# A change to a kernel

A Trainium2 kernel in raw Bass. Each change is traced through the code before it is run; then its result is given, and at the end why.

## The inputs

From the reference program:

~~~python
D_MODEL = 1024
BATCH = 1
SEQ = 512
DEPTH = 1
N_HEADS = 8
HEAD_DIM = 64
ATTN_WIDTH = N_HEADS * HEAD_DIM
KV_LATENT = 128
IDX_HEADS = 4
IDX_DIM = 32
TOPK_MAX = 256
Q_BLOCK = 128
ATTN_SCALE = HEAD_DIM ** -0.5
IDX_W_SCALE = (IDX_HEADS ** -0.5) * (IDX_DIM ** -0.5)
POOL_WINDOWS = (2, 4, 8, 16)
POOL_GROUPS = 4
POOL_GROUP_DIM = 128
POOL_WIDTH = POOL_GROUPS * POOL_GROUP_DIM
N_EXPERTS = 32
TOP_K = 4
D_FF = D_MODEL // 2
MOE_BLOCK = 512
SWIGLU_LIMIT = 7.0
SWIGLU_ALPHA = 1.702
RMS_EPS = 1e-6
COL_WIDTHS = (ATTN_WIDTH, KV_LATENT, IDX_HEADS * IDX_DIM, IDX_DIM, IDX_HEADS, POOL_WIDTH, D_MODEL, D_MODEL)
IN_WIDTH = sum(COL_WIDTHS)
SPLIT_OFFSETS = tuple(int(v) for v in np.cumsum(COL_WIDTHS)[:-1])
kernel_name = 'hybrid_dsa_pool_moe_adaln'
_drawn_inputs = setup_inputs
def setup_inputs(seed: int = 0) -> dict:
    key = jax.random.key(seed)
    ks = jax.random.split(key, 24)
    f32 = jnp.float32
    nrm = lambda k, shp, s: jax.random.normal(k, shp, f32) * s
    D = D_MODEL
    return {
        'x': nrm(ks[0], (BATCH, SEQ, D), 1.0),
        'c': nrm(ks[1], (BATCH, D), 1.0),
        'norm1_g': 1.0 + nrm(ks[2], (DEPTH, D), 0.05),
        'norm2_g': 1.0 + nrm(ks[3], (DEPTH, D), 0.05),
        'w_ada': nrm(ks[4], (DEPTH, D, 6 * D), 0.5 * D ** -0.5),
        'b_ada': nrm(ks[5], (DEPTH, 6 * D), 0.02),
        'w_in': nrm(ks[6], (DEPTH, D, IN_WIDTH), D ** -0.5),
        'kv_norm_g': 1.0 + nrm(ks[7], (DEPTH, KV_LATENT), 0.05),
        'w_uk': nrm(ks[8], (DEPTH, KV_LATENT, N_HEADS, HEAD_DIM), HEAD_DIM ** -0.5),
        'w_uv': nrm(ks[9], (DEPTH, KV_LATENT, N_HEADS, HEAD_DIM), KV_LATENT ** -0.5),
        'w_pool': nrm(ks[10], (DEPTH, POOL_GROUPS, POOL_GROUP_DIM, POOL_GROUP_DIM), POOL_GROUP_DIM ** -0.5),
        'pool_scale': 1.0 + nrm(ks[11], (DEPTH, POOL_WIDTH), 0.1),
        'w_a_up': nrm(ks[12], (DEPTH, ATTN_WIDTH, D), ATTN_WIDTH ** -0.5),
        'w_b_up': nrm(ks[13], (DEPTH, POOL_WIDTH, D), POOL_WIDTH ** -0.5),
        'w_out': nrm(ks[14], (DEPTH, D, D), D ** -0.5),
        'w_router': nrm(ks[15], (DEPTH, D, N_EXPERTS), D ** -0.5),
        'b_router': nrm(ks[16], (DEPTH, N_EXPERTS), 0.01),
        'w_gu': nrm(ks[17], (DEPTH, N_EXPERTS, D, 2 * D_FF), D ** -0.5),
        'b_gu': nrm(ks[18], (DEPTH, N_EXPERTS, 2 * D_FF), 0.02),
        'w_down': nrm(ks[19], (DEPTH, N_EXPERTS, D_FF, D), D_FF ** -0.5),
        'b_down': nrm(ks[20], (DEPTH, N_EXPERTS, D), 0.02),
        'final_g': 1.0 + nrm(ks[21], (D,), 0.05),
    }
def setup_inputs(seed=0):
    import zlib
    import numpy as np
    out = dict(_drawn_inputs(seed))
    spreads = {}
    factors = {'norm1_g': 2.991,
     'kv_norm_g': 4.879,
     'b_router': 11.006,
     'b_gu': 8.0,
     'b_down': 23.288,
     'norm2_g': 2.769}
    for name, (base, spread) in spreads.items():
        noise = np.random.default_rng([zlib.crc32(name.encode()), seed]).standard_normal(out[name].shape)
        drawn = base * np.exp(spread * noise) if base else spread * noise
        out[name] = __import__('jax').numpy.asarray(drawn.astype(out[name].dtype))
    for name, factor in factors.items():
        out[name] = (out[name] * factor).astype(out[name].dtype)
    return out
~~~

## The kernel

This version passes the check below. Parts that the changes do not touch are left out, as marked.

~~~python
import math
from contextlib import ExitStack
import concourse.bass as bass
from concourse import mybir
from concourse.alu_op_type import AluOpType as ALU
F32 = mybir.dt.float32
BF16 = mybir.dt.bfloat16
F32R = mybir.dt.float32r
U32 = mybir.dt.uint32
ACT = mybir.ActivationFunctionType
AX = mybir.AxisListType
P = 128
T, D = 512, 1024
C = T // P
KD = D // P
H, HD = 8, 64
# ... lines 17 to 23 left out
NE, TOPK, DFF = 32, 4, 512
KF = DFF // P
LIMIT, ALPHA, EPS = 7.0, 1.702, 1e-6
# ... lines 27 to 36 left out
HIDDEN = -1e30
NOWHERE = 4096.0
# ... lines 39 to 48 stand in the diff
          slots=SLOTS):
    ctx = ExitStack()
    with ctx:
        def sb(name, shape, dt=F32):
            return ctx.enter_context(nc.sbuf_tensor(name, shape, dt))
        def sem(name):
            return ctx.enter_context(nc.semaphore(name))
# ... lines 56 to 59 left out
        mix = sb("mix", [P, 4096])
        attn = sb("attn", [P, 5184])
        small = sb("small", [P, 2048])
# ... lines 63 to 67 left out
        maskb = sb("maskb", [P, 1280])
        icnt = sb("icnt", [P, PG, PAD])
        ident = sb("ident", [P, P])
# ... lines 71 to 95 left out
        cmax = sb("cmax", [P, 1])
# ... lines 97 to 102 stand in the diff
        parts = ExitStack()
        h_hi = parts.enter_context(nc.sbuf_tensor("h_hi", [P, KD, T], F32R))
        wb_hl = parts.enter_context(nc.sbuf_tensor("wb_hl", [P, 2, 2, KD, P], F32R))
        zo_hl = parts.enter_context(nc.sbuf_tensor("zo_hl", [P, 2, PG, T], F32R))
        parts.enter_context(nc.sbuf_tensor("parts_gap", [P, 4096], F32))
        h_lo = parts.enter_context(nc.sbuf_tensor("h_lo", [P, KD, T], F32R))
        parts.close()
# ... lines 110 to 124 stand in the diff
        qT = area_b[:, 2048:4096].rearrange("p (g t) -> p g t", g=PG)
        dT = qT
        h2 = area_a[:, :].rearrange("p (c d) -> p c d", c=C)
# ... lines 128 to 137 left out
        g2b = attn[:, 3072:4096]
# ... lines 139 to 156 left out
        first = natural[:, 0:C * slots].rearrange("p (c s) -> p c s", c=C)
# ... lines 158 to 160 left out
        OHE = 4
        LATE_GROUPS = {1: (2,), 2: (3,), 3: (4, 5), 4: (6, 7)}
# ... lines 163 to 165 left out
        b3 = maskb[0:3 * NE, 0:512].bitcast(BF16)
        braw = T3[0:3 * NE, 0:2, :].rearrange("p a t -> p (a t)")
        bres = uvp[0:3 * NE, :, :].rearrange("p a t -> p (a t)")
# ... lines 169 to 178 stand in the diff
        fgb = late[:, 2:4, :].rearrange("p a t -> p (a t)")
        def ada_piece(j):
            return w_ada[0, :, j * CH:(j + 1) * CH].rearrange("(p k) n -> p k n", k=KD)
        def in_piece(at, width):
            return w_in[0, :, at:at + width].rearrange("(k p) n -> p k n", p=P)
        PIECES = ([("a", j, ada_piece(j)) for j in range(4)]
# ... lines 185 to 194 left out
        FR = 4
        slot_of = [0, 1, 2, 3, 0, 1] + [2, 0, 1] + [2, 0, 2] + [1, 2, 1] + [2, 2] + [0] + [2, 1] + [0] + [2, 1]
        before = [None if n < FR else max(m for m in range(n) if slot_of[m] == slot_of[n])
                  for n in range(len(PIECES))]
        NFP = len(PIECES)
# ... lines 200 to 209 left out
        JOBS = ([("sv", 0, "D")]
# ... lines 211 to 252 left out
        number = {(k, i): n for n, (k, i, _) in enumerate(JOBS)}
        emptied = [sum(1 for j in JOBS[:n + 1] if j[2] == JOBS[n][2]) for n in range(len(JOBS))]
        def bank(kind, i=0):
# ... lines 256 to 265 left out
        job_done = sem("job_done")
# ... lines 267 to 271 left out
        h2_out, wt_out, y_begun = sem("h2_out"), sem("wt_out"), sem("y_begun")
# ... lines 273 to 285 left out
        up_ok, prod_ok = sem("up_ok"), sem("prod_ok")
        mask_ok, oh_ok, oh_used, idx_ok = sem("mask_ok"), sem("oh_ok"), sem("oh_used"), sem("idx_ok")
# ... lines 288 to 303 stand in the diff
        ov_tx, ov_xt, ov_gu, ov_gt, ov_th, ov_av = (sem("ov_" + n) for n in
                                                    ("tx", "xt", "gu", "gt", "th", "av"))
        ov_ta, ov_at, ov_dn, ov_y, ov_add = (sem("ov_" + n) for n in ("ta", "at", "dn", "y", "add"))
        ov_rk, ov_i1, ov_up, ov_wc = (sem("ov_" + n) for n in ("rk", "i1", "up", "wc"))
# ... lines 308 to 315 left out
        def spread(row, n=D):
            return row.rearrange("(o n) -> o n", o=1).broadcast_to([P, n])
        def up_source(e, q):
# ... lines 319 to 349 stand in the diff
        BLOCKS = [(kind, m) for kind, count in (("q", 4), ("pool", PG), ("gb", KD), ("ga", KD)) for m in range(count)]
# ... lines 351 to 361 left out
        def buffer_free(eng, kb):
            if turn_no[kb] >= 2:
# ... lines 364 to 366 left out
                else:
                    eng.wait_ge(job_done, number[kind, m] + 1)
        def up_w_block(kind, m):
            return piece("wb" if kind == "B" else "wa")[:, :, m * P:(m + 1) * P]
        def block_w(n):
# ... lines 372 to 378 stand in the diff
            sp.dma_start(cnd[:, 0, :], c[0, :].rearrange("(p k) -> p k", k=KD)).then_inc(c_in, 16)
            sp.dma_start(X[:, :, :], rows(x[0])).then_inc(x_in, 16)
            sp.dma_start(sv[0:16, :], b_ada[0, 0:2 * D].rearrange("(r n) -> r n", n=P)).then_inc(sv_in, 16)
            sp.dma_start(sv[16:24, :], norm1_g[0].rearrange("(r n) -> r n", n=P)).then_inc(sv_in, 16)
            sp.dma_start(sv[24:28, :], pool_scale[0].rearrange("(r n) -> r n", n=P)).then_inc(sv_in, 16)
            def used(n):
                kind, i, _ = PIECES[n]
# ... lines 386 to 393 left out
            for n, (kind, i, src) in enumerate(PIECES):
                if n >= FR:
                    used(before[n])
                sp.dma_start(piece(kind, i), src).then_inc(piece_in[slot_of[n]], 16)
                if n == 3:
                    sp.dma_start(kvgb[:, :], spread(kv_norm_g[0], LAT)).then_inc(kvg_in, 16)
                if n == 5:
                    sp.dma_start(wr[:, :, :], w_router[0].rearrange("(p k) n -> p k n", k=KD)).then_inc(wr_in, 16)
                    sp.dma_start(br[:, :], b_router[0].rearrange("(e o) -> e o", o=1)).then_inc(wr_in, 16)
# ... lines 403 to 465 stand in the diff
            for ch in range(C):
                sp.wait_ge(res_ok, ch + 1)
                sp.dma_start(rows(out[0])[:, ch, :], res[:, ch, :]).then_inc(out_done, 16)
            sp.wait_ge(out_done, 16 * C)
        @block.gpsimd
        def _(pool):
# ... lines 472 to 644 left out
        def _(act):
# ... lines 646 to 739 left out
            for g in range(NGR):
# ... lines 741 to 760 left out
                if g == 0:
                    for i in range(PG):
                        nc.scalar.activation(zT[:, i, :], job("z", i), ACT.Copy,
                                             scale=svT[:, 24 + i:25 + i]).then_inc(by_act, 1)
# ... lines 765 to 774 left out
            act.wait_ge(job_done, number["B", KD - 1] + 1)
# ... lines 776 to 778 left out
            for m in range(KD):
                src = job("ga", m)
                if m >= 2:
                    act.wait_ge(by_vec, emptied[number["A", m - 2]])
# ... lines 783 to 801 stand in the diff
                buffer_free(act, ("merged", k))
                nc.scalar.activation(merged_part(k, 0), mT[:, k, :], ACT.Copy)
                nc.scalar.activation(w_out_part(k, 0), piece("wo", 0)[:, k, :], ACT.Copy).then_inc(o_hi_ok, 1)
            def h2T_copy(ch):
                for half in range(2):
                    nc.scalar.activation(h2T[:, 4 * half:4 * half + 4, ch * P:(ch + 1) * P],
                                         job("h2T", 2 * ch + half).rearrange("p (k t) -> p k t", k=4),
                                         ACT.Copy).then_inc(by_act, 1)
# ... lines 810 to 824 left out
            logits(C - 1)
# ... lines 826 to 892 stand in the diff
            for ch in range(C):
                act.wait_ge(x2_ok, ch + 1)
                link(nc.scalar.activation(res[:, ch, :], Yin[:, ch, :], ACT.Square, accum_out=ss4[:, ch:ch + 1]))
# ... lines 896 to 898 left out
        def _(dve):
# ... lines 900 to 980 left out
                v.tensor_tensor(row, job("row", j)[32 * r:32 * r + 1, :], row, ALU.add).then_inc(by_vec, 1)
# ... lines 982 to 1051 left out
            for m in range(KD):
# ... lines 1053 to 1059 left out
                dve.wait_ge(by_act, emptied[number["ga", m]])
# ... lines 1061 to 1064 left out
                    up_low("A", m + 1)
            for k in range(1, KD):
# ... lines 1067 to 1081 stand in the diff
                dve.wait_ge(ss3_ok, ch + 1)
# ... lines 1083 to 1087 left out
            def x1_half(ch, half):
                b_ = job("out", 2 * ch + half)
                sl = slice(half * CH, (half + 1) * CH)
# ... lines 1091 to 1127 left out
            link(v.scalar_tensor_tensor(out=rankm[:, :, :], in0=b_[:, 0:C * NE].rearrange("p (c e) -> p c e", c=C),
                                        scalar=1.0, in1=mask[:, :, :], op0=ALU.add, op1=ALU.mult))
# ... lines 1130 to 1156 stand in the diff
                link(v.tensor_scalar(ixa[:, 1, lo:lo + n], b_[:, :, 0], float(P), None, ALU.mult))
                link(v.tensor_tensor(ixa[:, 1, lo:lo + n], b_[:, :, 1], ixa[:, 1, lo:lo + n], ALU.add))
# ... lines 1159 to 1167 left out
            v.tensor_tensor(first, iota[:, 0:slots].rearrange("p (a s) -> p a s", a=1).broadcast_to([P, C, slots]),
# ... lines 1169 to 1214 stand in the diff
            expert(4, 0, groups=LATE_GROUPS[4])
# ... lines 1216 to 1230 left out
                                       None, ALU.is_equal)
# ... lines 1232 to 1239 stand in the diff
                with dve.Fori(0, OVER) as r:
# ... lines 1241 to 1243 left out
                    with dve.Fori(0, NE) as e:
# ... lines 1245 to 1253 left out
                        v.tensor_scalar(ixa[:, 1, 0:1], b_[:, 0:1], float(P), None, ALU.mult).then_inc(ov_i1, 1)
                        dve.wait_ge(ov_i1, n * 2 + 1)
# ... lines 1256 to 1270 stand in the diff
                link(v.reciprocal(rstd4[:, ch:ch + 1], ss4[:, ch:ch + 1]))
                v.scalar_tensor_tensor(out=res[:, ch, :], in0=Yin[:, ch, :], scalar=rstd4[:, ch:ch + 1], in1=fgb,
                                       op0=ALU.mult, op1=ALU.mult).then_inc(res_ok, 1)
            for ch in range(C):
                dve.wait_ge(y_in[ch], 16)
                dve.wait_ge(yb_done, ch + 1)
                v.tensor_tensor(Yin[:, ch, :].rearrange("p (a n) -> p a n", a=2), ps[:, 2 * ch:2 * ch + 2, :],
                                Yin[:, ch, :].rearrange("p (a n) -> p a n", a=2), ALU.add).then_inc(x2_ok, 1)
# ... lines 1279 to 1283 left out
        def _(pe):
            mm = nc.tensor.matmul
# ... lines 1286 to 1305 left out
            for i in range(8):
# ... lines 1307 to 1309 left out
                for k in range(4):
                    at = (4 * half + k) * P
# ... lines 1312 to 1449 left out
            def h2_turn(ch):
                pe.wait_ge(h2_ok, ch + 1)
                for half in range(2):
                    b_ = start("h2T", 2 * ch + half)
                    for k in range(4):
                        at = (4 * half + k) * P
# ... lines 1456 to 1498 left out
            def turn_rows(b, done):
                for k in range(KD):
# ... lines 1501 to 1529 stand in the diff
                    pe.wait_ge(idx_ok, 2)
                for e in range(g * OHE, (g + 1) * OHE):
                    b_ = bank("ix", min(g, 1))
                    at = 3 * (e if g == 0 else e - OHE)
# ... lines 1534 to 1543 left out
            last.then_inc(tx_done, 1)
# ... lines 1545 to 1610 stand in the diff
                    with pe.Fori(0, NE) as e:
# ... lines 1612 to 1616 left out
                        pe.wait_ge(ov_xg, n * 16 + 16)
# ... lines 1618 to 1628 stand in the diff
            pe.wait_ge(onehot_ok, 1)
            pe.wait_ge(y_ok, NE)
# ... lines 1631 to 1653 left out
~~~

## The check

Each version is built for the chip and then run in the instruction-level simulator with its race detector on. The run must end, and the outputs must be finite and agree with the reference within bounds. A version can fail by a data race, a semaphore race, a deadlock, NaN or inf, wrong values, a read of memory that it has not written, or a refusal by the build. The simulator fills memory that was never written with NaN and refuses most reads of bytes that still belong to an earlier tile.

## Change 1, to the kernel above

~~~diff
--- before.py
+++ after.py
@@ -39,10 +39,10 @@
 SLOTS = 96
 HX = D + NE
 CH = 512
-HK = KD // 2
-KFR = 2
-NG = 4
-SEQ = KD + KFR
+SA, SB = 64, SLOTS - 64
+NH = 16
+RUN = 8
+PER = 6
 SIG_MAX = 1.0 / (1.0 + math.exp(-ALPHA * LIMIT))
 def trunk(nc, x, c, norm1_g, norm2_g, w_ada, b_ada, w_in, kv_norm_g, w_uk, w_uv, w_pool, pool_scale,
           w_a_up, w_b_up, w_out, w_router, b_router, w_gu, b_gu, w_down, b_down, final_g, out,
@@ -97,6 +97,7 @@
         cmaxi = sb("cmaxi", [P, 1], U32)
         sel3 = sb("sel3", [3 * NE, NE], BF16)
         WC = sb("WC", [P, 2])
+        chosen = sb("chosen", [3 * NE, 2], BF16)
         iug = sb("iug", [P, 2], U32)
         ius = sb("ius", [P, 2], U32)
         ps = ctx.enter_context(nc.psum_tensor("ps", [P, 8, CH], F32))
@@ -110,15 +111,9 @@
         X = sb("X", [P, C, D])
         ring3 = sb("ring3", [P, 4096])
         ring = [ring012[:, 0, :], ring012[:, 1, :], ring012[:, 2, :], ring3[:, :]]
-        early = ExitStack()
-        hT = early.enter_context(nc.sbuf_tensor("hT", [P, KD, T], F32))
-        area_b = early.enter_context(nc.sbuf_tensor("area_b", [P, 4096], F32))
-        area_a = early.enter_context(nc.sbuf_tensor("area_a", [P, 4096], F32))
-        early.close()
-        late = sb("late", [P, 4, T])
-        xhl = sb("xhl", [P, 2, KD, slots], F32R)
-        ahl = sb("ahl", [P, 2, KFR, slots], F32R)
-        whl = sb("whl", [P, NG, 2, D], F32R)
+        hT = sb("hT", [P, KD, T])
+        area_b = sb("area_b", [P, 4096])
+        area_a = sb("area_a", [P, 4096])
         q_latT = hT
         xn = area_a[:, :].rearrange("p (c d) -> p c d", c=C)
         zT = area_b[:, 0:2048].rearrange("p (g t) -> p g t", g=PG)
@@ -169,10 +164,13 @@
         XG = apad[:, :, :].rearrange("p g t -> p (g t)").rearrange("p (b d) -> p b d", b=2)
         xgT = mix[:, 0:KD * slots].rearrange("p (k s) -> p k s", k=KD)
         Y = mix[:, 1024:3072].rearrange("p (b d) -> p b d", b=2)
-        up1 = mix[0:slots, 3584:4096]
-        th = attn[0:slots, 512:1024]
-        av = attn[0:slots, 1024:1536]
-        actT = attn[:, 1536:1536 + KF * slots].rearrange("p (k s) -> p k s", k=KF)
+        up1, th, av = (t.rearrange("p (c q) -> p c q", c=3) for t in
+                       (mix[:, 3584:3584 + 3 * P], attn[:, 512:512 + 3 * P], attn[:, 1024:1024 + 3 * P]))
+        actT = attn[:, 1536:1536 + 3 * P].rearrange("p (c s) -> p c s", c=3)
+        by_chunk = ps[:, 0:2, :].rearrange("p b n -> p (b n)")[:, 0:6 * P].rearrange("p (c u q) -> p c u q", c=3, u=2)
+        gates, ups = by_chunk[:, :, 0, :], by_chunk[:, :, 1, :]
+        b3_of = maskb[0:3 * NE, 0:512].bitcast(BF16).rearrange("p (u g c q) -> p g c u q", u=2, g=2, c=2)
+        late = small[:, :].rearrange("p (a t) -> p a t", a=4)
         combine = late[:, 0, :]
         place31 = late[0:slots, 1, 0:C]
         bdn = Y[P - NE:P, 1, :]
@@ -288,16 +286,13 @@
         b3_ok = sem("b3_ok")
         act_chain, dve_chain, pool_chain = sem("act_chain"), sem("dve_chain"), sem("pool_chain")
         xg_in = [sem("xg_in0"), sem("xg_in1")]
-        up_in = [[sem(f"up_in{p_}_{q}") for q in range(4)] for p_ in range(2)]
-        down_in = [sem("down_in0"), sem("down_in1")]
+        half_in = [sem(f"half_in{i}") for i in range(NH)]
+        half_used = sem("half_used")
         tx_done = sem("tx_done")
         first_ok = sem("first_ok")
         th_ok, av_ok = sem("th_ok"), sem("av_ok")
-        hi_ok, lo_ok = sem("hi_ok"), sem("lo_ok")
-        granule_used = sem("granule_used")
-        xh_ok, xl_ok = sem("xh_ok"), sem("xl_ok")
-        ta_done, actT_ok, dn_done, y_ok = sem("ta_done"), sem("actT_ok"), sem("dn_done"), sem("y_ok")
-        ah_ok, al_ok = sem("ah_ok"), sem("al_ok")
+        xg_ok = sem("xg_ok")
+        ta_done, actT_ok, y_ok = sem("ta_done"), sem("actT_ok"), sem("y_ok")
         y_added = sem("y_added")
         ov_go, ov_w, ov_oh, ov_ix, ov_idx, ov_xg = (sem("ov_" + n) for n in
                                                     ("go", "w", "oh", "ix", "idx", "xg"))
@@ -319,31 +314,19 @@
             gu = w_gu[0, bass.ds(e, 1), :, :].rearrange("a (p k) n -> p (a k n)", k=KD)
             return gu[:, q * PAIR:(q + 1) * PAIR]
         def down_source(e, q):
-            dn = w_down[0, bass.ds(e, 1), :, :].rearrange("a (p k) n -> p (a k n)", k=KF)
-            return dn[:, q * PAIR:(q + 1) * PAIR]
+            dn = w_down[0, bass.ds(e, 1), :, :].rearrange("a (k p) n -> p (a k) n", k=KF)
+            return dn[:, 2 * q:2 * q + 2, :]
         PAIR = 2 * D
-        up_home = [[ring[slot_of[NFP - 3]], ring[FR - 1]], [ring[slot_of[NFP - 2]], ring[slot_of[NFP - 1]]]]
-        down_home = X[:, :, :].rearrange("p c d -> p (c d)")
-        Yin = up_home[0][0].rearrange("p (c d) -> p c d", c=C)
-        res = up_home[1][0].rearrange("p (c d) -> p c d", c=C)
-        def up_half(parity, q):
-            return up_home[parity][q // 2][:, (q % 2) * PAIR:(q % 2 + 1) * PAIR]
-        def down_half(q):
-            return down_home[:, q * PAIR:(q + 1) * PAIR]
-        def up_at(e, i):
-            return i if isinstance(e, int) and e == 0 else e * SEQ - KFR + i
-        def down_at(e, i):
-            if isinstance(e, int) and e == NE - 1:
-                return NE * SEQ - KFR + i
-            return e * SEQ + SEQ - KFR + KD + i
-        def up_buffer(e, parity, i):
-            return up_at(e if isinstance(e, int) else 2 + parity, i) % NG
-        def down_buffer(e, parity, i):
-            return down_at(e if isinstance(e, int) else 2 + parity, i) % NG
-        def gu_part(parity, i):
-            return up_half(parity, i // 2)[:, (i % 2) * D:(i % 2 + 1) * D]
-        def down_part(i):
-            return down_half(i // 2)[:, (i % 2) * D:(i % 2 + 1) * D]
+        homes = [area_b[:, :], ring[slot_of[NFP - 3]], ring3[:, :], ring[slot_of[NFP - 2]], ring[slot_of[NFP - 1]],
+                 hT[:, :, :].rearrange("p k t -> p (k t)"), X[:, :, :].rearrange("p c d -> p (c d)"), area_a[:, :]]
+        Yin = homes[0].rearrange("p (c d) -> p c d", c=C)
+        res = homes[1].rearrange("p (c d) -> p c d", c=C)
+        def half_home(n):
+            return homes[n % NH // 2][:, (n % 2) * PAIR:(n % 2 + 1) * PAIR]
+        def up_no(e, q):
+            return q if isinstance(e, int) and e == 0 else e * PER - 2 + q
+        def down_no(e, q):
+            return e * PER + (4 if isinstance(e, int) and e == NE - 1 else 8) + q
         def front_came(eng, kind, i=0):
             n = place[kind, i]
             eng.wait_ge(piece_in[slot_of[n]], 16 * (slot_of[:n + 1].count(slot_of[n])))
@@ -372,7 +355,7 @@
             kind, m = BLOCKS[n]
             return piece(kind, m // 4)[:, :, (m % 4) * P:(m % 4 + 1) * P]
         def turned(b):
-            return ps[:, b, :].rearrange("p (k s) -> p k s", k=4)[:, :, 0:slots]
+            return ps[:, b:b + 2, :].rearrange("p b (k s) -> p (b k) s", k=4)[:, :, 0:slots]
         block = ctx.enter_context(nc.Block())
         @block.sync
         def _(sp):
@@ -403,63 +386,59 @@
             sp.wait_ge(job_done, number["ga", KD - 1] + 1)
             for ch in range(C):
                 sp.dma_start(X[:, ch, :], rows(x[0])[:, ch, :]).then_inc(x_back[ch], 16)
-            def load_up(e, parity, q):
-                sp.dma_start(up_half(parity, q), up_source(e, q)).then_inc(up_in[parity][q], 16)
-            def load_down(e, q):
-                sp.dma_start(down_half(q), down_source(e, q)).then_inc(down_in[q], 16)
+            def load_up(e, q, n):
+                sp.dma_start(half_home(n), up_source(e, q)).then_inc(half_in[n % NH], 16)
+            def load_down(e, q, n):
+                sp.dma_start(half_home(n).rearrange("p (k n) -> p k n", k=2), down_source(e, q)).then_inc(half_in[n % NH], 16)
+            load_up(0, 0, 0)
+            load_up(0, 1, 1)
             used(NFP - 3)
-            load_up(0, 0, 0)
-            load_up(0, 0, 1)
+            load_up(0, 2, 2)
+            load_up(0, 3, 3)
             sp.wait_ge(job_done, number["out", 2 * C - 2] + 1)
-            load_up(0, 0, 2)
-            load_up(0, 0, 3)
-            load_up(1, 1, 0)
-            load_up(1, 1, 1)
+            for q in range(4):
+                load_up(1, q, 4 + q)
             used(NFP - 1)
-            load_up(1, 1, 2)
-            load_up(1, 1, 3)
+            load_down(0, 0, 8)
+            load_down(0, 1, 9)
+            sp.wait_ge(job_done, number["rout", C - 1] + 1)
+            load_up(2, 0, 10)
+            load_up(2, 1, 11)
             sp.wait_ge(y_begun, 16 * C)
-            load_down(0, 0)
-            load_down(0, 1)
-            sp.wait_ge(job_done, number["rout", C - 1] + 1)
+            load_up(2, 2, 12)
+            load_up(2, 3, 13)
+            sp.wait_ge(tx_done, 1)
+            sp.wait_ge(h2_out, 16 * C)
+            load_down(1, 0, 14)
+            load_down(1, 1, 15)
             sp.dma_start(bdn, b_down[0]).then_inc(bd_in, 16)
             sp.dma_start(fgb, spread(final_g)).then_inc(fg_in, 16)
-            def up_split(e, i):
-                sp.wait_ge(lo_ok, up_at(e, i) + 1)
-            def refill(e, b, this=True, next_=True):
-                for q in (2, 3):
-                    up_split(e, 2 * q + 1)
-                    if this:
-                        load_up(e + 2, b, q)
-                sp.wait_ge(lo_ok, down_at(e - 1, KFR - 1) + 1)
-                load_down(e, 0)
-                if next_:
-                    for q in (0, 1):
-                        up_split(e + 1, 2 * q + 1)
-                        load_up(e + 3, 1 - b, q)
-                sp.wait_ge(dn_done, e)
-                load_down(e, 1)
-            for q in range(4):
-                up_split(0, 2 * q + 1)
-                load_up(2, 0, q)
+            def refill(e, r):
+                for q in range(4):
+                    sp.wait_ge(half_used, up_no(e, q) - NH + 1)
+                    load_up(e, q, r * PER - 2 + q)
+                for q in range(2):
+                    sp.wait_ge(half_used, down_no(e - 1, q) - NH + 1)
+                    load_down(e - 1, q, r * PER + 2 + q)
+            for e in range(3, RUN):
+                refill(e, e)
+            with sp.Fori(1, NE // RUN - 1) as i:
+                for r in range(RUN):
+                    refill(i * RUN + r, r)
+            for e in range(NE - RUN, NE):
+                refill(e, e)
             for q in range(2):
-                up_split(1, 2 * q + 1)
-                load_up(3, 1, q)
-            with sp.Fori(0, NE // 2 - 2) as i:
-                refill(i * 2 + 1, 1)
-                refill(i * 2 + 2, 0)
-            refill(NE - 3, 1, next_=False)
-            refill(NE - 2, 0, this=False, next_=False)
-            refill(NE - 1, 1, this=False, next_=False)
+                sp.wait_ge(half_used, down_no(NE - 1, q) - NH + 1)
+                load_down(NE - 1, q, down_no(NE - 1, q))
             most = sp.value_load(cmaxi[0:1, 0:1], min_val=0, max_val=T)
             with sp.If(most > slots):
                 with sp.Fori(0, OVER) as r:
                     with sp.Fori(0, NE) as e:
                         sp.wait_ge(ov_go, r * NE + e + 1)
                         for q in range(4):
-                            sp.dma_start(up_half(0, q), up_source(e, q)).then_inc(ov_w, 16)
+                            sp.dma_start(half_home(q), up_source(e, q)).then_inc(ov_w, 16)
                         for q in range(2):
-                            sp.dma_start(down_half(q), down_source(e, q)).then_inc(ov_w, 16)
+                            sp.dma_start(half_home(4 + q).rearrange("p (k n) -> p k n", k=2), down_source(e, q)).then_inc(ov_w, 16)
             sp.wait_ge(moe_done, 1)
             for ch in range(C):
                 sp.dma_start(Yin[:, ch, :], rows(y_dram)[:, ch, :]).then_inc(y_in[ch], 16)
@@ -783,19 +762,6 @@
                 nc.scalar.activation(relu[:, m % 2, :], src, ACT.Tanh, scale=0.5).then_inc(by_act, 1)
                 up_high("A", m)
                 block_high(block_no["ga", m] + 2)
-            def hi_part(n, buf, part):
-                if not isinstance(n, int) or n >= NG:
-                    act.wait_ge(granule_used, n - NG + 1)
-                nc.scalar.activation(whl[:, buf, 0, :], part, ACT.Copy).then_inc(hi_ok, 1)
-            def up_high_parts(e, parity, lo, hi, half_e):
-                for i in range(lo, hi):
-                    if i % 2 == 0:
-                        act.wait_ge(up_in[parity][i // 2], half_e * 16 + 16)
-                    hi_part(up_at(e, i), up_buffer(e, parity, i), gu_part(parity, i))
-            def down_high_parts(e, parity):
-                act.wait_ge(down_in[0], e * 16 + 16)
-                for i in range(KFR):
-                    hi_part(down_at(e, i), down_buffer(e, parity, i), down_part(i))
             for k in range(KD):
                 front_came(act, "wo", 0)
                 act.wait_ge(by_vec, emptied[number["A", k]])
@@ -826,67 +792,55 @@
             act.wait_ge(nm_ok, 1)
             for ch in range(C):
                 nc.scalar.activation(ex[:, ch, :], lg[:, ch, 0:NE], ACT.Exp, bias=nm1[:, ch:ch + 1]).then_inc(ex_ok, 1)
-            up_high_parts(0, 0, 0, 2, 0)
-            def xgT_copy(ok):
-                nc.scalar.activation(xgT[:, 0:4, :], turned(4), ACT.Copy)
-                nc.scalar.activation(xgT[:, 4:8, :], turned(5), ACT.Copy).then_inc(ok, 1)
-            def rows_high(e):
+            def rows_copy(e, b):
                 act.wait_ge(tx_done, e + 1)
-                nc.scalar.activation(xhl[:, 0, 0:4, :], turned(4), ACT.Copy)
-                nc.scalar.activation(xhl[:, 0, 4:8, :], turned(5), ACT.Copy).then_inc(xh_ok, 1)
+                nc.scalar.activation(chosen[:, b:b + 1], sel3[:, bass.ds(e, 1)], ACT.Copy)
+                nc.scalar.activation(xgT[:, :, :], turned(4), ACT.Copy).then_inc(xg_ok, 1)
             def gate_sigmoid(e):
-                act.wait_ge(granule_used, up_at(e, KD))
-                nc.scalar.activation(th, ps[0:slots, 0, :], ACT.Sigmoid, scale=ALPHA).then_inc(th_ok, 1)
+                act.wait_ge(half_used, up_no(e, 3) + 1)
+                nc.scalar.activation(th, gates, ACT.Sigmoid, scale=ALPHA).then_inc(th_ok, 1)
             def token_weights(e, b):
                 nc.scalar.activation(WC[0:slots, b:b + 1], XG[0:slots, b, bass.ds(e + D, 1)], ACT.Copy).then_inc(wc_ok, 1)
+            def turned_act():
+                return ps[:, 6, 0:3 * P].rearrange("p (c s) -> p c s", c=3)
             def actT_copy(e):
                 act.wait_ge(ta_done, e + 1)
-                nc.scalar.activation(actT[:, KFR:KF, :], turned(6)[:, KFR:KF, :], ACT.Copy).then_inc(actT_ok, 1)
-                nc.scalar.activation(ahl[:, 0, :, :], turned(6)[:, 0:KFR, :], ACT.Copy).then_inc(ah_ok, 1)
-            def expert(e, b, half_e, last=False):
-                up_high_parts(e, b, HK, KD, half_e)
-                down_high_parts(e - 1, 1 - b)
-                if not last:
-                    up_high_parts(e + 1, 1 - b, 0, 2, half_e + b)
+                nc.scalar.activation(actT, turned_act(), ACT.Copy).then_inc(actT_ok, 1)
+            def expert(e, b, last=False):
                 gate_sigmoid(e)
                 if not last:
-                    rows_high(e + 1)
-                    up_high_parts(e + 1, 1 - b, 2, HK, half_e + b)
+                    rows_copy(e + 1, 1 - b)
                 actT_copy(e)
                 if not last:
                     act.wait_ge(y_ok, e)
                     token_weights(e + 1, 1 - b)
-            rows_high(0)
-            act.wait_ge(h2_out, 16 * C)
-            up_high_parts(0, 0, 2, KD, 0)
+            rows_copy(0, 0)
             act.wait_ge(xg_in[0], 16)
             token_weights(0, 0)
-            up_high_parts(1, 1, 0, 2, 0)
             gate_sigmoid(0)
-            rows_high(1)
+            rows_copy(1, 1)
             token_weights(1, 1)
-            up_high_parts(1, 1, 2, HK, 0)
             actT_copy(0)
-            expert(1, 1, 0)
-            expert(2, 0, 1)
+            expert(1, 1)
+            expert(2, 0)
             with act.Fori(1, NE // 2 - 1) as i:
-                expert(i * 2 + 1, 1, i)
-                expert(i * 2 + 2, 0, i + 1)
+                expert(i * 2 + 1, 1)
+                expert(i * 2 + 2, 0)
             act.wait_ge(wtT_done, 1)
             nc.scalar.activation(combine[P - NE:P, :], ps[P - NE:P, 7, :], ACT.Copy).then_inc(wtT_ok, 1)
-            expert(NE - 1, 1, NE // 2 - 1, last=True)
-            down_high_parts(NE - 1, 1)
+            expert(NE - 1, 1, last=True)
             most = act.value_load(cmaxi[0:1, 0:1], min_val=0, max_val=T)
             with act.If(most > slots):
                 with act.Fori(0, OVER) as r:
                     with act.Fori(0, NE) as e:
                         n = r * NE + e
                         act.wait_ge(ov_tx, n + 1)
-                        xgT_copy(ov_xt)
-                        act.wait_ge(ov_gu, n * 2 + 1)
-                        nc.scalar.activation(th, ps[0:slots, 0, :], ACT.Sigmoid, scale=ALPHA).then_inc(ov_th, 1)
+                        nc.scalar.activation(chosen[:, 0:1], sel3[:, bass.ds(e, 1)], ACT.Copy)
+                        nc.scalar.activation(xgT[:, :, :], turned(4), ACT.Copy).then_inc(ov_xt, 1)
+                        act.wait_ge(ov_gu, n + 1)
+                        nc.scalar.activation(th, gates, ACT.Sigmoid, scale=ALPHA).then_inc(ov_th, 1)
                         act.wait_ge(ov_ta, n + 1)
-                        nc.scalar.activation(actT[:, :, :], turned(6), ACT.Copy).then_inc(ov_at, 1)
+                        nc.scalar.activation(actT, turned_act(), ACT.Copy).then_inc(ov_at, 1)
                         nc.scalar.activation(WC[0:slots, 0:1], XG[0:slots, 0, bass.ds(e + D, 1)], ACT.Copy).then_inc(ov_wc, 1)
             act.wait_ge(ss_ok, 1)
             link(nc.scalar.activation(ss4[:, 0:1], eps, ACT.Sqrt))
@@ -1067,15 +1021,6 @@
                 merged_low(k)
             dve.wait_ge(rows_in, 64)
             link(v.scalar_tensor_tensor(out=A2b, in0=A2b, scalar=1.0, in1=n2b, op0=ALU.add, op1=ALU.mult))
-            def lo_part(n, buf, part):
-                dve.wait_ge(hi_ok, n + 1)
-                v.tensor_tensor(whl[:, buf, 1, :], part, whl[:, buf, 0, :], ALU.subtract).then_inc(lo_ok, 1)
-            def up_low_parts(e, parity, lo, hi):
-                for i in range(lo, hi):
-                    lo_part(up_at(e, i), up_buffer(e, parity, i), gu_part(parity, i))
-            def down_low_parts(e, parity):
-                for i in range(KFR):
-                    lo_part(down_at(e, i), down_buffer(e, parity, i), down_part(i))
             def by_k(row):
                 return row.rearrange("p (q k) -> p k q", k=KD)
             def h2_rows(ch):
@@ -1130,27 +1075,16 @@
             v.tensor_copy(cmaxi[:, :], cmax[:, :])
             v.tensor_scalar(rankm[:, :, :], rankm[:, :, :], -1.0, None, ALU.add).then_inc(by_vec, 1)
             dve.wait_ge(by_vec, emptied[number["rank", 0]])
-            def rows_low(e):
-                dve.wait_ge(xh_ok, e + 1)
-                for half in range(2):
-                    ks = slice(4 * half, 4 * half + 4)
-                    last = v.tensor_tensor(xhl[:, 1, ks, :], turned(4 + half), xhl[:, 0, ks, :], ALU.subtract)
-                last.then_inc(xl_ok, 1)
-            def act_low(e):
-                dve.wait_ge(ah_ok, e + 1)
-                v.tensor_tensor(ahl[:, 1, :, :], turned(6)[:, 0:KFR, :], ahl[:, 0, :, :], ALU.subtract).then_inc(al_ok, 1)
-            def by_f(row):
-                return row.rearrange("s (q k) -> s k q", k=KF)
             def activate(up_done, th_done, gate, prod, done, n):
                 dve.wait_ge(*up_done)
-                v.tensor_scalar(up1, ps[0:slots, 1, :], LIMIT + 1.0, 1.0 - LIMIT, ALU.min, ALU.max).then_inc(gate, 1)
+                dve.wait_ge(*th_done)
+                v.tensor_scalar(up1, ups, LIMIT + 1.0, 1.0 - LIMIT, ALU.min, ALU.max).then_inc(gate, 1)
                 dve.wait_ge(gate, n)
-                dve.wait_ge(*th_done)
                 v.scalar_tensor_tensor(out=up1, in0=th, scalar=SIG_MAX, in1=up1, op0=ALU.min,
                                        op1=ALU.mult).then_inc(prod, 1)
                 dve.wait_ge(prod, n)
-                v.scalar_tensor_tensor(out=av.rearrange("s (k q) -> s k q", k=KF), in0=by_f(ps[0:slots, 0, :]),
-                                       scalar=LIMIT, in1=by_f(up1), op0=ALU.min, op1=ALU.mult).then_inc(done, 1)
+                v.scalar_tensor_tensor(out=av, in0=gates, scalar=LIMIT, in1=up1, op0=ALU.min,
+                                       op1=ALU.mult).then_inc(done, 1)
             def token_rows(b_, lo, n):
                 b_ = b_[:, 0:3 * n].rearrange("p (e a) -> p e a", a=3)
                 v.tensor_scalar(ixa[:, 0, lo:lo + n], b_[:, :, 2], -NOWHERE, NOWHERE, ALU.mult, ALU.add)
@@ -1169,46 +1103,37 @@
                             rankm[:, :, 0:1].broadcast_to([P, C, slots]), ALU.is_equal).then_inc(first_ok, 1)
             one_hot(0)
             token_softmax()
-            up_low_parts(0, 0, 0, 2)
             one_hot(1)
-            rows_low(0)
             dve.wait_ge(oh_used, 1)
             token_rows(bank("ix", 0), 0, OHE).then_inc(idx_ok, 1)
-            up_low_parts(0, 0, 2, KD)
             dve.wait_ge(oh_used, 2)
             token_rows(bank("ix", 1), OHE, OHE).then_inc(idx_ok, 1)
+            def weigh(b, done):
+                for g in range(2):
+                    sl = slice(g * CH, (g + 1) * CH)
+                    v.scalar_tensor_tensor(out=Y[0:SA, b, sl], in0=ps[SA * g:SA * (g + 1), 2, :], scalar=WC[0:SA, b:b + 1],
+                                           in1=g2b[0:SA, sl], op0=ALU.mult, op1=ALU.mult)
+                for j in range(4):
+                    sl = slice(j * 2 * P, (j + 1) * 2 * P)
+                    last = v.scalar_tensor_tensor(out=Y[SA:slots, b, sl], in0=ps[SB * j:SB * (j + 1), 3, 0:2 * P],
+                                                  scalar=WC[SA:slots, b:b + 1], in1=g2b[SA:slots, sl],
+                                                  op0=ALU.mult, op1=ALU.mult)
+                last.then_inc(done, 1)
             def weighted(e, b, reused=True):
-                dve.wait_ge(dn_done, e + 1)
+                dve.wait_ge(half_used, down_no(e, 1) + 1)
                 dve.wait_ge(wc_ok, e + 1)
                 if reused:
                     dve.wait_ge(y_added, e * 16 - 16)
-                for half in range(2):
-                    sl = slice(half * CH, (half + 1) * CH)
-                    last = v.scalar_tensor_tensor(out=Y[0:slots, b, sl], in0=ps[0:slots, 2 + half, :],
-                                                  scalar=WC[0:slots, b:b + 1], in1=g2b[0:slots, sl],
-                                                  op0=ALU.mult, op1=ALU.mult)
-                last.then_inc(y_ok, 1)
+                weigh(b, y_ok)
             def gated(e):
-                activate((granule_used, up_at(e, KD)), (th_ok, e + 1), up_ok, prod_ok, av_ok, e + 1)
-            def expert(e, b, reused=True, last=False, groups=()):
-                up_low_parts(e, b, HK, KD)
-                down_low_parts(e - 1, 1 - b)
+                activate((half_used, up_no(e, 3) + 1), (th_ok, e + 1), up_ok, prod_ok, av_ok, e + 1)
+            def expert(e, b, reused=True, groups=()):
                 for g in groups:
                     one_hot(g)
-                if not last:
-                    up_low_parts(e + 1, 1 - b, 0, 2)
                 gated(e)
-                if not last:
-                    rows_low(e + 1)
-                    up_low_parts(e + 1, 1 - b, 2, HK)
                 weighted(e - 1, 1 - b, reused)
-                act_low(e)
             dve.wait_ge(g2_in, 16)
-            up_low_parts(1, 1, 0, 2)
             gated(0)
-            rows_low(1)
-            up_low_parts(1, 1, 2, HK)
-            act_low(0)
             expert(1, 1, reused=False, groups=LATE_GROUPS[1])
             expert(2, 0, reused=False, groups=LATE_GROUPS[2])
             expert(3, 1, groups=LATE_GROUPS[3])
@@ -1232,8 +1157,7 @@
             last.then_inc(onehot_ok, 1)
             dve.wait_ge(bd_in, 16)
             v.tensor_tensor(bdn, bdn, g2b[P - NE:P, :], ALU.mult).then_inc(bd_ok, 1)
-            expert(NE - 1, 1, last=True)
-            down_low_parts(NE - 1, 1)
+            expert(NE - 1, 1)
             weighted(NE - 1, 1)
             most = dve.value_load(cmaxi[0:1, 0:1], min_val=0, max_val=T)
             with dve.If(most > slots):
@@ -1256,15 +1180,10 @@
                         v.tensor_tensor(ixa[:, 1, 0:1], b_[:, 1:2], ixa[:, 1, 0:1], ALU.add).then_inc(ov_i1, 1)
                         dve.wait_ge(ov_i1, n * 2 + 2)
                         v.tensor_tensor(iug[:, 0:1], ixa[:, 0, 0:1], ixa[:, 1, 0:1], ALU.add).then_inc(ov_idx, 1)
-                        activate((ov_gu, n * 2 + 2), (ov_th, n + 1), ov_up, ov_gt, ov_av, n + 1)
+                        activate((ov_gu, n + 1), (ov_th, n + 1), ov_up, ov_gt, ov_av, n + 1)
                         dve.wait_ge(ov_wc, n + 1)
                         dve.wait_ge(ov_dn, n + 1)
-                        for half in range(2):
-                            sl = slice(half * CH, (half + 1) * CH)
-                            last = v.scalar_tensor_tensor(out=Y[0:slots, 0, sl], in0=ps[0:slots, 2 + half, :],
-                                                          scalar=WC[0:slots, 0:1], in1=g2b[0:slots, sl],
-                                                          op0=ALU.mult, op1=ALU.mult)
-                        last.then_inc(ov_y, 1)
+                        weigh(0, ov_y)
             dve.wait_ge(fg_in, 16)
             def result(ch):
                 dve.wait_ge(ss4_ok, ch + 1)
@@ -1501,29 +1420,50 @@
                     last = nc.tensor.transpose(ps[:, 4 + k // 4, (k % 4) * P:(k % 4) * P + slots],
                                                XG[0:slots, b, k * P:(k + 1) * P], ident[0:slots, 0:slots])
                 last.then_inc(done, 1)
-            def biases(e, half):
+            def biases(b):
                 pe.wait_ge(b3_ok, 1)
-                mm(ps[0:slots, half, :], sel3[:, bass.ds(e, 1)].broadcast_to([3 * NE, slots]), b3[:, half * CH:(half + 1) * CH],
-                   start=True, stop=False)
-            def up_whole(e, done):
-                for half in range(2):
-                    biases(e, half)
-                    for k in range(KD):
-                        last = mm(ps[0:slots, half, :], xgT[:, k, :], gu_part(0, k)[:, half * CH:(half + 1) * CH], start=False,
-                                  stop=(k == KD - 1))
-                    last.then_inc(done, 1)
-            def up_parts(e, parity, lo, hi):
-                if lo == 0:
-                    for half in range(2):
-                        biases(e, half)
-                for k in range(lo, hi):
-                    pe.wait_ge(lo_ok, up_at(e, k) + 1)
-                    at = up_buffer(e, parity, k)
-                    for a, b in ((0, 0), (0, 1), (1, 0)):
-                        for half in range(2):
-                            last = mm(ps[0:slots, half, :], xhl[:, a, k, :], whl[:, at, b, half * CH:(half + 1) * CH],
-                                      start=False, stop=(k == KD - 1 and a == 1))
-                    last.then_inc(granule_used, 1)
+                for g in range(2):
+                    mm(ps[SA * g:SA * (g + 1), 0, :], chosen[:, b:b + 1].broadcast_to([3 * NE, SA]), b3_of[:, g, :, :, :],
+                       start=True, stop=False, tile_position=(0, SA * g))
+                for j in range(4):
+                    mm(ps[SB * j:SB * (j + 1), 1, 0:2 * P], chosen[:, b:b + 1].broadcast_to([3 * NE, SB]),
+                       b3_of[:, j // 2, j % 2, :, :], start=True, stop=False, tile_position=(0, SB * j))
+            def up_pair(q, w):
+                w = w.rearrange("p (k u g c q) -> p k g c u q", k=2, u=2, g=2, c=2)
+                for i in range(2):
+                    k = 2 * q + i
+                    for g in range(2):
+                        mm(ps[SA * g:SA * (g + 1), 0, :], xgT[:, k, 0:SA], w[:, i, g, :, :, :], start=False,
+                           stop=(k == KD - 1), tile_position=(0, SA * g))
+                    for j in range(4):
+                        last = mm(ps[SB * j:SB * (j + 1), 1, 0:2 * P], xgT[:, k, SA:slots], w[:, i, j // 2, j % 2, :, :],
+                                  start=False, stop=(k == KD - 1), tile_position=(0, SB * j))
+                return last
+            def down_pair(q, w):
+                w = w.rearrange("p (k n) -> p k n", k=2)
+                for i in range(2):
+                    k = 2 * q + i
+                    for g in range(2):
+                        mm(ps[SA * g:SA * (g + 1), 2, :], actT[:, k % 2, SA * (k // 2):SA * (k // 2) + SA],
+                           w[:, i, g * CH:(g + 1) * CH], start=(k == 0), stop=(k == KF - 1), tile_position=(0, SA * g))
+                    for j in range(4):
+                        last = mm(ps[SB * j:SB * (j + 1), 3, 0:2 * P], actT[:, 2, SB * k:SB * (k + 1)],
+                                  w[:, i, 2 * P * j:2 * P * (j + 1)], start=(k == 0), stop=(k == KF - 1),
+                                  tile_position=(0, SB * j))
+                return last
+            def came(n, rounds):
+                pe.wait_ge(half_in[n % NH], rounds * 48 + n // NH * 16 + 16)
+            def up(e, r, rounds=0):
+                biases(r % 2)
+                for q in range(4):
+                    n = q if isinstance(e, int) and e == 0 else r * PER - 2 + q
+                    came(n, rounds)
+                    up_pair(q, half_home(n)).then_inc(half_used, 1)
+            def down(e, r, rounds=0):
+                for q in range(2):
+                    n = down_no(e, q) if isinstance(e, int) else r * PER + 8 + q
+                    came(n, rounds)
+                    down_pair(q, half_home(n)).then_inc(half_used, 1)
             def places(g):
                 pe.wait_ge(oh_ok, g + 1)
                 if g == 2:
@@ -1545,66 +1485,44 @@
             places(0)
             start("ix", 1)
             places(1)
-            pe.wait_ge(xl_ok, 1)
-            up_parts(0, 0, 0, KD)
+            pe.wait_ge(xg_ok, 1)
+            up(0, 0)
             def turn_act(done):
-                for k in range(KF):
-                    last = nc.tensor.transpose(ps[:, 6, k * P:k * P + slots], av[:, k * P:(k + 1) * P],
-                                               ident[0:slots, 0:slots])
+                for c in range(3):
+                    last = nc.tensor.transpose(ps[:, 6, c * P:(c + 1) * P], av[:, c, :], ident[:, :])
                 last.then_inc(done, 1)
-            def down(done):
-                for half in range(2):
-                    for k in range(KF):
-                        last = mm(ps[0:slots, 2 + half, :], actT[:, k, :], down_part(k)[:, half * CH:(half + 1) * CH],
-                                  start=(k == 0), stop=(k == KF - 1))
-                last.then_inc(done, 1)
-            def down_parts(e, parity):
-                pe.wait_ge(actT_ok, e + 1)
-                pe.wait_ge(al_ok, e + 1)
-                for i in range(KFR):
-                    pe.wait_ge(lo_ok, down_at(e, i) + 1)
-                    at = down_buffer(e, parity, i)
-                    for a, b in ((0, 0), (0, 1), (1, 0)):
-                        for half in range(2):
-                            last = mm(ps[0:slots, 2 + half, :], ahl[:, a, i, :], whl[:, at, b, half * CH:(half + 1) * CH],
-                                      start=(i == 0 and a + b == 0), stop=False)
-                    last.then_inc(granule_used, 1)
-                pe.wait_ge(down_in[1], e * 16 + 16)
-                for k in range(KFR, KF):
-                    for half in range(2):
-                        last = mm(ps[0:slots, 2 + half, :], actT[:, k, :], down_part(k)[:, half * CH:(half + 1) * CH],
-                                  start=False, stop=(k == KF - 1))
-                last.then_inc(dn_done, 1)
-            def expert(e, b, half_e, first=False, last=False, groups=()):
+            def expert(e, b, half_e, r, rounds=0, groups=(), first=False, last=False):
                 if not first:
-                    pe.wait_ge(xl_ok, e + 1)
-                    up_parts(e, b, 0, KD)
+                    pe.wait_ge(xg_ok, e + 1)
+                    up(e, r, rounds)
                 if not last:
                     pe.wait_ge(xg_in[1 - b], (half_e + b) * 16 + 16)
                     turn_rows(1 - b, tx_done)
                 for g in groups:
                     places(g)
                 if not first:
+                    pe.wait_ge(actT_ok, e)
                     if not isinstance(e, int) or e > 1:
                         pe.wait_ge(y_ok, e - 1)
-                    down_parts(e - 1, 1 - b)
+                    down(e - 1, r - 1, rounds)
                 pe.wait_ge(av_ok, e + 1)
                 turn_act(ta_done)
-            expert(0, 0, 0, first=True)
-            for e in range(1, 6):
-                expert(e, e % 2, e // 2, groups=LATE_GROUPS.get(e, ()))
-            with pe.Fori(3, NE // 2 - 1) as i:
-                expert(i * 2, 0, i)
-                expert(i * 2 + 1, 1, i)
-            expert(NE - 2, 0, NE // 2 - 1)
+            for e in range(RUN):
+                expert(e, e % 2, e // 2, e, groups=LATE_GROUPS.get(e, ()), first=(e == 0))
+            with pe.Fori(1, NE // RUN - 1) as i:
+                for r in range(RUN):
+                    expert(i * RUN + r, r % 2, i * (RUN // 2) + r // 2, r, i)
+            for e in range(NE - RUN, NE - 1):
+                expert(e, e % 2, e // 2, e)
             pe.wait_ge(wt_ok, 1)
             for ch in range(C):
                 last = mm(ps[P - NE:P, 7, ch * P:(ch + 1) * P], wts[:, ch, :], ident[:, :], start=True, stop=True,
                           tile_position=(0, P - NE))
             last.then_inc(wtT_done, 1)
-            expert(NE - 1, 1, NE // 2 - 1, last=True)
+            expert(NE - 1, 1, NE // 2 - 1, NE - 1, last=True)
+            pe.wait_ge(actT_ok, NE)
             pe.wait_ge(y_ok, NE - 1)
-            down_parts(NE - 1, 1)
+            down(NE - 1, NE - 1)
             most = pe.value_load(cmaxi[0:1, 0:1], min_val=0, max_val=T)
             with pe.If(most > slots):
                 with pe.Fori(0, OVER) as r:
@@ -1618,11 +1536,16 @@
                         turn_rows(0, ov_tx)
                         pe.wait_ge(ov_xt, n + 1)
                         pe.wait_ge(ov_w, n * 96 + 96)
-                        up_whole(e, ov_gu)
+                        biases(0)
+                        for q in range(4):
+                            last = up_pair(q, half_home(q))
+                        last.then_inc(ov_gu, 1)
                         pe.wait_ge(ov_av, n + 1)
                         turn_act(ov_ta)
                         pe.wait_ge(ov_at, n + 1)
-                        down(ov_dn)
+                        for q in range(2):
+                            last = down_pair(q, half_home(4 + q))
+                        last.then_inc(ov_dn, 1)
                 pe.wait_ge(ov_y, OVER * NE)
             pe.wait_ge(wtT_ok, 1)
             pe.wait_ge(bd_ok, 1)
~~~

### Trace

1. Hunks in order.
 - Constants: `SA, SB = 64, 32`, `NH = 16`, `RUN = 8`, `PER = 6`.
 - `chosen` is a new [96, 2] bf16 tile.
 - `hT`, `area_b`, `area_a` become permanent. The late `xhl`, `ahl`, `whl` go, and `late` moves into `small`.
 - `up1`, `th`, `av`, `actT` become [P, 3, 128]. `gates` and `ups` view banks 0-1.
 - Semaphores: `half_in[16]`, `half_used` and `xg_ok` replace the split ones.
 - Weights: eight `homes`, 16 halves, with numbering `up_no`/`down_no`. `turned` spans two banks.
 - SP: new load order and `refill`.
 - ACT: splits dropped, `rows_copy` and `chosen` added.
 - DVE: splits dropped, `weigh` added, wait order changed in `activate`.
 - PE: column-tiled `biases`, `up_pair`, `down_pair`; loops of 8 experts. The overflow path follows.

2. Space. The old scoped peak was `hT`+`area_b`+`area_a` = 3 × 16384 = 49152 bytes; the late set was 8192+6144+1536+32768 = 48640. The new permanent set is 49152, plus a few bytes for `chosen`. Growth over the old peak is tiny. Semaphores: 18 removed (8+2+8), 18 added.

3. Half numbering against PE order. PE issues up(0) as 0-3, up(1) as 4-7, down(0) as 8-9, up(2) as 10-13, down(1) as 14-15. `up_no(e)` = 6e-2+q gives 4 and 10; `down_no(e)` = 6e+8+q gives 8 and 14. At the end up(31) = 184-187, down(30) = 188-189, and `down_no(31)` = 6·31+4 = 190. The total is 192, so every count matches.

4. Arrival waits. `came` waits `rounds * 48 + n // NH * 16 + 16`. For e=8 (i=1, r=0), n=-2: -2 % 16 = 14, -2 // 16 = -1, so the wait is 48. The true number is 46, the third load of half 14, so 48 is right. Down there has n = -6+8 = 2 against true 50: wait 64, the fourth load of half 2. For e=24, static, n=142: half 14, wait 144, the ninth load. `down(e-1, r-1)` takes the integer branch in static trips. These close.

5. Refills. `refill(3, 3)` loads n=16 after `half_used` ≥ 16-16+1 = 1, so half 0 has been read. Down(2) is n=20, and `down_no(2)-15` = 5. In the loop i=1,2 covers e=8..23, and static trips cover 3-7 and 24-31. The final pair 190, 191 waits for 175 and 176. Each half has one load in flight per semaphore, as the Trainium skill's DMA page demands of a semaphore per slot. Matmuls complete in program order there too, so one increment on the last matmul of a pair covers all of its reads.

6. First loads of homes. `slot_of` ends 0, 2, 1, so homes[1] is ring[0] after `used(NFP - 3)`, ring3 and ring[2] come after job out 2C-2, and ring[1] after `used(NFP - 1)`; these match the old waits. `hT` follows the last rout job, X follows `y_begun`, `area_a` (h2) follows `h2_out` and rout. `area_b` is loaded right after the last ga job. Printed contents are `zT`, `qT`, `dT`; does anything else live there? Lines 128-137 are left out; no printed line reads `area_b` after that job. Not settled further.

7. Layout of up. `w` columns are u·512 + g·256 + c·128 + q. Bank 0, partitions 64g: tokens 0-63, columns (c, u, q). Bank 1, partitions 32j: tokens 64-95, chunk j = 2g+c, columns (u, q). `by_chunk` takes 768 words: chunks 0, 1 in bank 0 and chunk 2 in bank 1, 256 each; `gates` is u=0. All 128 partitions of those columns are written. `b3_of` uses the same order.

8. Layout of down. After the transposes, `actT[:, c, 64g+s]` holds chunk 2g+c. `down_pair` reads `actT[:, k % 2, SA * (k // 2):...]`: k=3 gives c=1, g=1, right. The tail is `actT[:, 2, 32k:32k+32]`. `down_source` changed to `(k p)`, matching the dropped `by_f` permutation. `weigh` maps bank 2 partitions 64g to columns 512g and bank 3 partitions 32j to columns 256j of rows 64-95.

9. PSUM bits. Groups sharing a bank sit on whole quadrants: 64-row tiles on two, 32-row tiles on one. By the Trainium skill's PSUM page a start clears only the quadrants written, and different column tiles may share a bank. No start erases another group's bits.

10. Operand legality. `weigh` reads one PSUM tensor; its SBUF operands `g2b[SA:slots]` and `WC[SA:slots]` start together. `th` and `up1` both start at 0. Starts are 0/32/64/96 with 32 rows, or 0/64 with 64. Matmul tile positions equal the output start partition. The moving operand `w[:, i, g, :, :, :]` has three free dimensions of 512 elements in all, against a flat 512 output: element counts agree. K=96 with a tile position remains a builder question the code does not answer.

11. Bank conflicts. ACT reads `gates` and DVE reads `ups` in the same banks. `dve.wait_ge(*th_done)` now precedes the `ups` read, so the sigmoid is finished. PE reaches banks 0-1 again only in up(e+1), after waiting `av_ok` e+1. Meanwhile it uses 4-5, ix, 2-3.

12. Reuse. `xgT` is single: `rows_copy(e+1)` follows `gate_sigmoid(e)`, which waited for all of up(e). Banks 4-5 for e+1 are written after up(e), which waited `xg_ok` e+1. `actT` for e+1 follows `ta_done` e+2, behind down(e) in PE order. Bank 6 is rewritten after `actT_ok`. Banks 2-3 are rewritten after `y_ok` e-1. `chosen[b]` is rewritten only after the earlier biases of that column ended. `WC` keeps its `y_ok` guard.

13. Is there a cycle at the start? PE up(0) needs `xg_ok` 1 from ACT, which needs `tx_done` 1, issued before. PE expert(0) turns rows 1, then waits `av_ok` 1, from DVE `gated(0)`, from `th_ok` 1. ACT then copies rows 1 and waits `ta_done` 1. PE up(1), down(0) need `actT_ok` 1; DVE `weighted(0)` needs `half_used` 10. Expert(2) needs `y_ok` 1. `places(2)` in PE expert 1 needs `oh_ok` 3, which DVE gives before `gated(1)`. SP's `tx_done` wait needs no later load. No cycle.

14. Who orders `sel3` before ACT's new read? Formerly PE waited `b3_ok`; ACT now waits `tx_done`, which follows the gather. The writer of `sel3` is left out. The gather lies far down the pool queue behind DVE's indices, so an early writer is probably ordered, but no printed line proves it.

15. New bytes: `xgT` in mix 0-767 during the main loop, partitions 96-127 of `up1`, `th`, `av`, and `small` for `late`. Their other owners are left out; `fgb` is loaded only after `tx_done` and `h2_out`, and `combine` near the end.

16. Overflow. `ov_gu` now rises once per n, and both readers wait `n + 1`. `chosen[:, 0:1]` is written before `ov_xt`, which PE awaits. `Yin` on `area_b` is loaded after `moe_done`.

17. Weighing: numbering, layout, banks and reuse all close on printed lines. What remains is a possible race on `sel3` or on aliases in unprinted lines, then a refusal over the tiled matmuls. The riskiest new access is ACT and DVE on banks 0-1, closed by the moved `dve.wait_ge(*th_done)`. A pass is the likelier result.

Verdict before the run: it passes the check (chance of passing: 70 in 100).

### Result

The version passed the check. It also gave the right result on a Trainium2 chip.

## Why change 1 passed

A near version failed with a data race:

~~~text
PsumBankConflict: PSUM bank conflict (core 0): Activation READ(ps) and the earlier DVE READ(ps) both use PSUM bank 0, partitions 0-31, and nothing orders them: the earlier instruction is DVE instruction #463 and engine Activation is only synchronized with DVE instructions through #458.
Prior Instruction I-2782 : DVE TensorScalarPtr wait:S[half_used]>=4 out=[dt.float32@mix_set+3584:[[4096, 128], [1, 384]]] in=[dt.float32@ps_set+128:[[4096, 128], [256, 3], [1, 128]], 8, -6] op0=AluOpType.min reverse0=False op1=AluOpType.max reverse1=False apply_transpose=False is_tensor_scalar_addr=False is_scalar_tensor_tensor=False is_tensor_tensor_scan=False negate_second_output=False  update:S[up_ok]++1
[cut]
~~~

From that version to this one:

~~~diff
--- before.py
+++ after.py
@@ -1078,7 +1078,7 @@
             def activate(up_done, th_done, gate, prod, done, n):
                 dve.wait_ge(*up_done)
+                dve.wait_ge(*th_done)
                 v.tensor_scalar(up1, ups, LIMIT + 1.0, 1.0 - LIMIT, ALU.min, ALU.max).then_inc(gate, 1)
                 dve.wait_ge(gate, n)
-                dve.wait_ge(*th_done)
                 v.scalar_tensor_tensor(out=up1, in0=th, scalar=SIG_MAX, in1=up1, op0=ALU.min,
                                        op1=ALU.mult).then_inc(prod, 1)
~~~

The near version broke in `activate`. In the kernel before the change the sigmoid read bank 0 (`ps[0:slots, 0, :]`) and the first clamp read bank 1, so the clamp could run before the `th_done` wait. After the change `gates` and `ups` are interleaved: chunks 0 and 1 of both lie in bank 0, chunk 2 in bank 1.

Without the moved wait, ACT's sigmoid and DVE's clamp are both released by `half_used` at `up_no(e, 3) + 1`, which is 4 for expert 0. The near version's message shows exactly that: the DVE instruction waits `S[half_used]>=4`, reads `ps_set+128` in three runs of 128 words spaced 256, and collides with the Activation read in bank 0, partitions 0-31. The columns differ, but the Trainium skill's PSUM page counts any two engines on one bank and quadrant as a collision, reads against reads included.

The moved `dve.wait_ge(*th_done)` puts the clamp after the finished sigmoid. The reverse direction also holds: the next sigmoid needs the next `up`, which PE issues after its `av_ok` wait, so after DVE's last read of `gates`. The overflow path calls the same `activate` with `ov_th`.

The trace in hindsight. The forecast was right. Step 11 decided it: it names the shared banks and the moved wait, the pair in the near version's message. Its account leaves the next sigmoid against DVE's reads implicit, but the `av_ok` chain it quotes covers that. Two details are false, though neither changes the outcome. Step 13 says `up(1)` needs `actT_ok` 1, but in PE's `expert` that wait stands after `up` and before `down`. Step 14 says `tx_done` follows the gather, but PE signals its first `tx_done` before `places(0)`, whose results DVE turns into the gather's indices, and ACT waits for `xg_in[0]` only after `rows_copy(0, 0)`. The gather therefore does not order ACT's first read of `sel3`.

Steps 6, 14 and 15 rested on left-out lines: other contents of `area_b`, the writer of `sel3`, other owners of `mix`, `attn` and `small`. The pass finds no race there in the checked run. The build also settles step 10's doubt about K=96 with a tile position. Whether the overflow branch ran is not shown, so step 16 stays a reading of the code.

To carry over. When a re-layout puts two engines' operands, formerly in separate PSUM banks, into the same bank and quadrant, check that a wait orders even their reads, and move an existing wait ahead of the first shared access.
